# A change to a kernel

A Trainium2 kernel in Tile. Each change is traced through the code before it is run; then its result is given, and at the end why.

## The inputs

From the reference program:

~~~python
D_MODEL = 1024
BATCH = 1
SEQ = 2048
DEPTH = 1
DEC_BATCH = 8
DEC_SEQ = 4
PAST_LEN = 16384
PAGE_SIZE = 128
D_MIX = D_MODEL
GLA_HEADS = 4
GLA_DV = (D_MIX // 2) // GLA_HEADS
GLA_DK = GLA_DV // 2
GLA_KW = GLA_HEADS * GLA_DK
GLA_VW = GLA_HEADS * GLA_DV
GLA_GATE_RANK = 16
GLA_GATE_TAU = 16.0
SSD_INNER = D_MIX - GLA_VW
SSD_HEAD_DIM = 64
SSD_HEADS = SSD_INNER // SSD_HEAD_DIM
SSD_GROUPS = 2
SSD_STATE = 128
SSD_CONV = 4
SSD_CONV_CH = SSD_INNER + 2 * SSD_GROUPS * SSD_STATE
CHUNK = 64
MEM_LEN = 256
XA_HEADS = 4
XA_HEAD_DIM = D_MODEL // XA_HEADS
D_FF = -(-8 * D_MODEL // (3 * 256)) * 256
IN_SIZES = (GLA_KW, GLA_KW, GLA_VW, GLA_VW, GLA_GATE_RANK, SSD_INNER, SSD_CONV_CH, SSD_HEADS)
IN_COLS = sum(IN_SIZES)
EPS = 1e-6
kernel_name = 'hymba_gla_ssd_xmem_step'
~~~

The reference program's inputs, by name, type and shape:

~~~text
x_prompt: float32 [1, 2048, 1024]
x_sample: float32 [8, 4, 1024]
mem_prompt: float32 [1, 256, 1024]
state_gla: float32 [1, 8, 4, 64, 128]
state_ssm: float32 [1, 8, 8, 64, 128]
state_conv: float32 [1, 8, 3, 1024]
cache_mem_k: float32 [1, 8, 256, 4, 256]
cache_mem_v: float32 [1, 8, 256, 4, 256]
ln_mix_pre: float32 [1, 1024]
ln_mix_post: float32 [1, 1024]
w_in: float32 [1, 1024, 3096]
gla_gate_w2: float32 [1, 16, 256]
gla_gate_b: float32 [1, 256]
gla_norm_w: float32 [1, 128]
ssd_conv_w: float32 [1, 4, 1024]
ssd_conv_b: float32 [1, 1024]
ssd_dt_bias: float32 [1, 8]
ssd_A_log: float32 [1, 8]
ssd_D: float32 [1, 8]
ssd_norm_w: float32 [1, 512]
w_out: float32 [1, 1024, 1024]
ln_xa_pre: float32 [1, 1024]
ln_xa_post: float32 [1, 1024]
mem_norm_w: float32 [1, 1024]
w_xq: float32 [1, 1024, 1024]
w_xk: float32 [1, 1024, 1024]
w_xv: float32 [1, 1024, 1024]
w_xo: float32 [1, 1024, 1024]
ln_ffn_pre: float32 [1, 1024]
ln_ffn_post: float32 [1, 1024]
w_gate: float32 [1, 1024, 2816]
w_up: float32 [1, 1024, 2816]
w_down: float32 [1, 2816, 1024]
~~~

## The kernel

This version passes the check below. Parts that the changes do not touch are left out, as marked.

~~~python
from collections import deque
from contextlib import ExitStack
import numpy as np
import concourse.bass as bass
import concourse.tile as tile
from concourse import mybir
from concourse._compat import with_exitstack
from concourse.masks import make_identity
F32 = mybir.dt.float32
F32R = mybir.dt.float32r
I32 = mybir.dt.int32
AF = mybir.ActivationFunctionType
ALU = mybir.AluOpType
PSUM = bass.MemoryType.PSUM
ENGINES = {getattr(mybir.EngineType, n) for n in ("PE", "DVE", "Activation", "Pool", "SP")}
P = 128
D = 1024
KT = D // P
BT = 512
CH = 128
NS = 32
NR = 8
FF = 2816
FT = FF // P
EPS = 1e-6
MEM = 256
AHEAD = 40
COLS = dict(gmix=KT, gxa=KT, gff=KT, gmem=KT, gate_b=2, glaw=1, convw=32, convb=8, dtb=8, alog=8, Dh=8, D=4, ssd_w=4)
def f(ap):
    return ap.bitcast(F32)
@with_exitstack
def hymba_kernel(ctx: ExitStack, tc: tile.TileContext, a: dict, o: dict, dbg: dict | None = None):
# ... lines 33 to 35 left out
    NB = seq // BT
    NCH = BT // CH
    const = ctx.enter_context(tc.tile_pool(name="const", bufs=1))
    sctx = ctx.enter_context(ExitStack())
    samp = sctx.enter_context(tc.tile_pool(name="samp", bufs=1, side="right"))
    small = ctx.enter_context(tc.tile_pool(name="small", bufs=4))
    wctx = ctx.enter_context(ExitStack())
    wp = wctx.enter_context(tc.tile_pool(name="wp", bufs=2))
    mx = ctx.enter_context(tc.tile_pool(name="mx", bufs=4, space=PSUM))
    actx2 = ctx.enter_context(ExitStack())
    acc = actx2.enter_context(tc.tile_pool(name="acc", bufs=4, space=PSUM))
    def mxt():
        return mx.tile([P, 512], F32, name="mx")
    def acct():
        return acc.tile([P, 512], F32, name="acc")
    side, back = deque(), deque()
    def step(q):
        while q:
            try:
                next(q[0])
                return
            except StopIteration:
                q.popleft()
    def drain(q):
        while q:
            step(q)
    def last_on(engine):
        for i in reversed(nc.cur_bb.bb.instructions):
            if i.engine == getattr(mybir.EngineType, engine) and i.name.startswith("I-"):
                return i.name
    def keep_behind(i, name):
        tc.add_manual_dep(i.ins, name, mybir.DependencyInfo(mybir.DependencyClass.NoSync, mybir.DependencyReason.DATA), reason="order of issue")
    NJ = seq // 256
    mixT = tc.dram_tile([NJ, P, 2048], F32, name="mixT")
    def cload(name, shape, src, eng=None):
        t = const.tile(shape, F32, name=name)
        (eng or nc.scalar).dma_start(out=t, in_=src)
        return t
    ident = const.tile([P, P], F32, name="ident")
    make_identity(nc, ident)
    ones = const.tile([P, P], F32, name="ones")
    nc.vector.memset(ones, 1.0)
    epst = const.tile([P, 1], F32, name="epst")
    nc.vector.memset(epst, EPS)
    nhalf = const.tile([P, 8], F32, name="nhalf")
# ... lines 81 to 90 left out
    def wload(src, pieces=1, pool=None, raws=None):
        raw = (raws or wp).tile([P, 1024], F32, name="wraw", bufs=2)
        nc.sync.dma_start(out=raw, in_=src)
        hi, lo = ((pool or wp).tile([P, 1024], F32R, name=n, bufs=1 if pool else 3) for n in ("whi", "wlo"))
        w = 1024 // pieces
        with tc.high_priority(offset=AHEAD):
            for c in range(pieces):
                cs = slice(c * w, (c + 1) * w)
                last[0] = nc.scalar.activation(hi[:, cs], raw[:, cs], AF.Copy)
                nc.vector.tensor_tensor(lo[:, cs], raw[:, cs], f(hi)[:, cs], op=ALU.subtract)
        return raw, hi, lo
    def three(ps, wh, wl, ah, al, start, stop, more=False):
        nc.tensor.matmul(ps, lhsT=wh, rhs=ah, start=start, stop=False, skip_group_check=more)
        nc.tensor.matmul(ps, lhsT=wh, rhs=al, start=False, stop=False, skip_group_check=more)
        nc.tensor.matmul(ps, lhsT=wl, rhs=ah, start=False, stop=stop, skip_group_check=more)
    def rstd_of(ss, n, width, rows=P, cols=1):
        ms = small.tile([P, 8], F32, name="ms")
        nc.vector.tensor_scalar(ms[:rows, :cols], ss, 1.0 / width, EPS, op0=ALU.mult, op1=ALU.add)
        rs = small.tile([P, 8], F32, name=n)
        nc.gpsimd.tensor_tensor(out=rs[:rows, :cols], in0=ms[:rows, :cols], in1=nhalf[:rows, :cols], op=ALU.pow)
        return rs
    def fold(dst, ps):
        nc.vector.tensor_copy(dst, ps[0:32])
        for g in range(1, 4):
            nc.vector.tensor_tensor(dst, ps[32 * g:32 * g + 32], dst, op=ALU.add)
    def softplus(out, ps, pl, rows, n):
        w = 8 * n
        x = pl.tile([P, 32], F32, name="spx")[:rows, :w]
        nc.vector.tensor_tensor(x.rearrange("p (c h) -> p c h", h=8), ps.rearrange("p (c h) -> p c h", h=8),
                                dtb[:rows].unsqueeze(1).broadcast_to([rows, n, 8]), op=ALU.add)
        e = pl.tile([P, 32], F32, name="spe")[:rows, :w]
        nc.scalar.activation(e, x, AF.Abs)
        nc.scalar.activation(e, e, AF.Exp, scale=-1.0)
        s = pl.tile([P, 32], F32, name="sps")[:rows, :w]
# ... lines 125 to 128 left out
        p = pl.tile([P, 32], F32, name="spp")[:rows, :w]
# ... lines 130 to 135 left out
    def logsig(out, pss, t, w):
        for j, ps in enumerate(pss):
            nc.scalar.activation(t[:, j], ps[:, 0:w], AF.Abs, bias=gate_b[:, j:j + 1])
            nc.vector.tensor_scalar(out[:, j], ps[:, 0:w], gate_b[:, j:j + 1], 0.0, op0=ALU.add, op1=ALU.min)
        nc.scalar.activation(t, t, AF.Exp, scale=-1.0)
        nc.scalar.activation(t, t, AF.Ln, bias=1.0)
        nc.vector.tensor_tensor(out, out, t, op=ALU.subtract)
    s_xbc = samp.tile([P, 8, NR, 7], F32, name="s_xbc")
    s_z = samp.tile([P, 4, NS], F32, name="s_z")
    s_g = samp.tile([P, 4, NS], F32, name="s_g")
    s_q = samp.tile([P, 2, NS], F32, name="s_q")
    s_k = samp.tile([P, 2, NS], F32, name="s_k")
    s_sp = samp.tile([40, NS], F32, name="s_sp")
    svs = tc.dram_tile([NS, 512], F32, name="svs")
    lctx = ExitStack()
    pa1 = lctx.enter_context(tc.tile_pool(name="pa1", bufs=1, reuse_waits="tile"))
    actx = ExitStack()
    def right_pool(name):
        return actx.enter_context(tc.tile_pool(name=name, bufs=1, side="right", reuse_waits="tile"))
# ... lines 155 to 157 left out
    def silu(*tiles):
        for t in tiles:
            tc.keep_in_program_order(nc.scalar.activation(t, t, AF.Silu))
        tc.keep_in_program_order(nc.scalar.preload_act_table_set("natural_log_exp_and_others"))
    xst, rbs = {}, {}
    nxt = deque()
    def tokens(b):
        has_s = b == 0
        T = BT + (NS if has_s else 0)
        rcol = None
        if has_s:
            rb = pa1.tile([P, T], F32, name="rb")
            xt = pa1.tile([P, D], F32, name="xt")
            nc.scalar.dma_start(out=xt[:NS], in_=a["xs"])
            sss = small.tile([P, 8], F32, name="ss")
            nc.scalar.activation(xt[:NS], xt[:NS], AF.Square, accum_out=sss[:NS, 0:1])
            rss = rstd_of(sss[:NS, 0:1], "rs", D, rows=NS)
            dg = pa1.tile([P, P], F32, name="dg", bufs=2)
# ... lines 176 to 179 left out
            rcol = pa1.tile([P, 8], F32, name="rcol")
            nc.vector.tensor_copy(rcol[:NS, 4:5], rss[:NS, 0:1])
        ss = small.tile([P, 8], F32, name="ss")
        if has_s:
            xts = pa.tile([P, 4, D], F32, name="xc")
        for i in range(4):
            if has_s:
                xt = xts[:, i]
            else:
                xt = pa1.tile([P, D], F32, name="xt")
# ... lines 190 to 193 left out
        if not has_s:
            rb = pa1.tile([P, T], F32, name="rb")
# ... lines 196 to 200 left out
        for i in range(4):
            dg = pa1.tile([P, P], F32, name="dg", bufs=2)
# ... lines 203 to 208 left out
    def xload(b, kt):
        t = pa1.tile([P, BT], F32, name="xr", bufs=XR)
        nc.scalar.dma_start(out=t, in_=a["xT"][kt * P:(kt + 1) * P, b * BT:(b + 1) * BT])
        return t
    def activations(b):
        has_s = b == 0
        T = BT + (NS if has_s else 0)
        xh, xl = [], []
        sx = None
        if has_s:
            sx = pa1.tile([P, 8, NS], F32, name="sx")
# ... lines 220 to 222 left out
        if has_s:
            for c in range(4):
                t = pa.tile([P, 4, BT], F32, name=("z", "bd")[c // 2]) if c % 2 == 0 else t
# ... lines 226 to 228 left out
        for kt in range(KT):
            h = pa1.tile([P, T], F32R, name=f"xh{kt}")
            l = pa1.tile([P, T], F32R, name=f"xl{kt}")
# ... lines 232 to 252 left out
    w2s = pstate.tile([96, 256], F32R, name="w2s")
    onesr = pstate.tile([P, P], F32R, name="onesr")
# ... lines 255 to 259 left out
    ahead = const.tile([P, 8], F32, name="ahead")
    nc.scalar.activation(ahead, alog, AF.Exp)
    nc.vector.tensor_scalar(ahead, ahead, -1.0, None, op0=ALU.mult)
    triu = const.tile([P, P], F32, name="triu")
    nc.gpsimd.affine_select(out=triu, in_=ones, pattern=[[1, P]], compare_op=ALU.is_ge, fill=0.0, base=0, channel_multiplier=-1)
    maski = pstate.tile([P, P], I32, name="maski")
    nc.vector.tensor_copy(maski, triu)
    carry = pstate.tile([P, 8, 3], F32, name="carry")
    nc.vector.memset(carry, 0.0)
    Sg = pstate.tile([P, 2, P], F32, name="Sg")
    nc.vector.memset(Sg, 0.0)
    Ss = pstate.tile([P, 512], F32, name="Ss")
    nc.vector.memset(Ss, 0.0)
    bmask = pstate.tile([16, 8], F32, name="bmask")
    nc.vector.tensor_tensor(bmask, ident[:16, 0:8], ident[:16, 8:16], op=ALU.add)
    sps = pstate.tile([96, BT], F32R, name="sps")
    nc.gpsimd.memset(f(sps), 0.0)
    rmask = pstate.tile([P, BT], F32, name="rmask")
# ... lines 278 to 283 left out
    def memory():
      with ExitStack() as mctx:
        pm = mctx.enter_context(tc.tile_pool(name="pm", bufs=1, side="right"))
        def mt_(shape, name, dt=F32, bufs=1):
            return pm.tile(shape, dt, name=name, bufs=bufs)
# ... lines 289 to 291 left out
        def load(q):
            r = mt_([P, 2, MEM], "memr", bufs=2)
            nc.scalar.dma_start(out=r, in_=a["memT"][q * 2 * P:(q + 1) * 2 * P].rearrange("(k p) m -> p k m", p=P))
            raws.append(r)
        def parts(q):
            r = raws[q]
            for k in range(2):
                kt = 2 * q + k
                nc.scalar.activation(mh[:, kt], r[:, k], AF.Copy, scale=gmem[:, kt:kt + 1])
                nc.vector.scalar_tensor_tensor(ml[:, kt], r[:, k], gmem[:, kt:kt + 1], f(mh)[:, kt], op0=ALU.mult, op1=ALU.subtract)
# ... lines 302 to 337 left out
    gq = const.tile([P, KT], F32, name="gq")
    nc.vector.tensor_scalar(gq, gxa, 1.0 / 16, None, op0=ALU.mult)
    wX = tc.dram_tile([3, 4, P, 4, 512], F32, name="wX")
    def quad_sums(i, w):
        pa2 = late["pa2"]
        for u in range(4):
            for c in (slice(0, 256), slice(256, 512)):
                t = []
                for n in range(2):
                    r = pa2.tile([P, 512], F32, name="fold", bufs=2)
                    nc.gpsimd.dma_start(out=r.rearrange("p (k c) -> p k c", k=2), in_=w[n, u].rearrange("p (k c) -> p k c", k=2)[:, :, c])
                    t += [r[:, 0:256], r[:, 256:512]]
                r = pa2.tile([P, 2, MEM], F32, name="fraw")
# ... lines 351 to 362 left out
    def folds(which):
        pa2 = late["pa2"]
        def fold_qk(n, h, Kh, Kl):
# ... lines 366 to 372 left out
            for u in range(2):
                t = pa2.tile([P, 512], F32, name="fold", bufs=2)
# ... lines 375 to 379 left out
        def fold_vo(n, h, Vh, Vl):
            pss = [acct() for _ in range(2)]
            _, wh, wl = wload(a["w_xo"][n, h])
            for mt in range(2):
                for d in range(2):
                    ms = slice(mt * P, (mt + 1) * P)
                    three(pss[mt], Vh[:, d, ms], Vl[:, d, ms], wh[:, d * 512:(d + 1) * 512], wl[:, d * 512:(d + 1) * 512], d == 0, d == 1)
            for mt in range(2):
                t = pa2.tile([P, 512], F32, name="fold", bufs=2)
                nc.scalar.copy(t, pss[mt])
                nc.gpsimd.dma_start(out=wvo[n, h][:, mt], in_=t)
        out, fold_ = ((o["mk"], fold_qk), (o["mv"], fold_vo))[which]
        for h in range(4):
            us = slice(2 * h, 2 * h + 2)
            raw = pa2.tile([P, 2, MEM], F32, name="fraw")
            nc.gpsimd.dma_start(out=raw, in_=kv[which, us].rearrange("u p m -> p u m"))
            nc.gpsimd.dma_start(out=out[2 * h * P:2 * (h + 1) * P].rearrange("(u p) m -> p u m", p=P), in_=raw)
            hi, lo = (pa2.tile([P, 2, MEM], F32R, name=n) for n in ("fh", "fl"))
# ... lines 398 to 403 left out
    def block(b):
        has_s = b == 0
        T = BT + (NS if has_s else 0)
# ... lines 407 to 409 left out
        def beside(folds=True):
            step(side)
            step(nxt)
            if folds or "pa2" not in late:
                step(back)
        def pieces(pss):
            if has_s:
                return [(pss[0][:, 0:272], 0, 272, False), (pss[1][:, 0:240], 272, 512, False), (pss[1][:, 240:272], 0, 32, True)]
            return [(pss[0], 0, 512, False)]
        def fm(u):
            _, wh, wl = w_first.pop() if w_first else wload(a["w_in_fm"][u])
            pss = [mxt() if has_s and u == 2 else acct() for _ in segs]
            for kt in range(KT):
                k0 = kt * P
                for si, (n0, n1) in enumerate(segs):
                    three(pss[si][:, :n1 - n0], wh[:, k0:k0 + P], wl[:, k0:k0 + P], xh[kt][:, n0:n1], xl[kt][:, n0:n1],
                          kt == 0, kt == KT - 1)
                if kt == 3 and u > 1 and has_s:
                    step(back)
            return pieces(pss)
        def fm_narrow(u):
            raw = wp.tile([P, 1024], F32, name="wraw", bufs=2)
            nc.sync.dma_start(out=raw, in_=a["w_in_fm"][u])
            both = wp.tile([P, 1024], F32R, name="whi", bufs=3)
# ... lines 434 to 443 left out
        def keep(dst, pp, lo, hi, of_s):
            if has_s:
                r = rb[:, BT:T] if of_s else rb[:, lo:hi]
                if len(dst.shape) == 3:
                    pp, r = (t.rearrange("p (r t) -> p r t", t=4) for t in (pp, r))
                nc.vector.tensor_tensor(dst, pp, r, op=ALU.mult)
            else:
                nc.scalar.copy(dst, pp)
        xc_ = pa.tile([P, 8, BT], F32, name="xc")
        xc = [xc_[:, i] for i in range(8)]
        for i in range(8):
            pre = pa.tile([P, 3 + BT], F32, name="pre", bufs=2)
# ... lines 456 to 465 left out
        sp = pa.tile([40, BT], F32, name="sp")
# ... lines 467 to 475 left out
        dt = pa.tile([P, 32], F32, name="dt")
        lcl = pa.tile([P, 64], F32, name="lcl")
        lc, ll = lcl[:, 0:32], lcl[:, 32:64]
        wl_ = pa.tile([P, 96], F32, name="wl_")
        wdec, ell, elc = (wl_[:, 32 * i:32 * i + 32] for i in range(3))
        lcT = pa.tile([16, BT], F32, name="lcT")
        def decays():
# ... lines 483 to 486 left out
            dA = pa.tile([P, 32], F32, name="dA")
# ... lines 488 to 498 left out
            hl = pa.tile([P, NCH, 16], F32R, name="hl")
# ... lines 500 to 508 left out
        em = pa.tile([P, 2, NCH], F32, name="em")
        el = pa.tile([P, 2, NCH], F32, name="el")
        ebl = pa.tile([P, 2, NCH], F32, name="ebl")
        bb = pa.tile([P, 4, BT], F32, name="bd")
        dd = [(bb[:, j], bb[:, 2 + j]) for j in range(2)]
        def gates():
# ... lines 515 to 522 left out
            logsig(bb[:, 0:2], pss, pa.tile([P, 2, BT], F32, name="R"), BT)
# ... lines 524 to 534 left out
            Rs.append(pa.tile([P, 8, CH], F32R, name="R"))
# ... lines 536 to 562 left out
        def s_tm(dst, psv):
            fold(dst, psv)
            nc.vector.tensor_scalar(dst, dst, rcol[:NS, 4:5], None, op0=ALU.mult)
        def s_turn(dst, psv, t):
            s_tm(t, psv)
            ps = mxt()
            for j in range(4):
                nc.tensor.transpose(ps[:, j * NS:(j + 1) * NS], t[:, j * P:(j + 1) * P], ident[:NS, :NS])
            nc.vector.tensor_copy(dst, ps[:, 0:4 * NS].rearrange("p (j t) -> p j t", t=NS))
            yield
        def silus(dst, ps):
            for i in range(4):
                tc.keep_in_program_order(nc.scalar.activation(dst[:, i], ps[i], AF.Silu, scale=rcol[:, i:i + 1] if has_s else 1.0))
        pz, psv = tm(0)
        drain(side)
        z_ = pa.tile([P, 4, 512], F32, name="z")
        silus(z_, pz)
        tc.keep_in_program_order(nc.scalar.preload_act_table_set("natural_log_exp_and_others"))
        if has_s:
            side.append(s_turn(s_z, psv, pa.tile([P, 512], F32, name="xdt")[:NS]))
# ... lines 583 to 586 left out
            for i in range(2):
                am = late["pa2"].tile([P, 4, P], F32, name=f"attm{i}")
# ... lines 589 to 593 left out
        def turned(first, c, y):
# ... lines 595 to 597 left out
            if c % 2 == 0:
                mts[first] = pa2.tile([P, 2, 4, CH], F32, name="mt", bufs=2)
# ... lines 600 to 608 left out
        def ssd_first(c):
            cs = slice(c * CH, (c + 1) * CH)
            R = Rs[0]
            nc.gpsimd.tensor_tensor(out=R[0:16], in0=lcT[:, cs].unsqueeze(1).broadcast_to([16, 8, CH]),
                                    in1=bmask.unsqueeze(2).broadcast_to([16, 8, CH]), op=ALU.mult)
            M = pa.tile([P, 8, CH], F32, name="M")
# ... lines 615 to 617 left out
            xdt = pa.tile([P, 512], F32, name="xdt")
            nc.vector.tensor_tensor(v3(xdt), v3(px), dt[:, c * 8:(c + 1) * 8].unsqueeze(2).broadcast_to([P, 8, 64]), op=ALU.mult)
            xD = pa.tile([P, 512], F32, name="xD")
            nc.vector.tensor_tensor(v3(xD), v3(px), Dh.unsqueeze(2).broadcast_to([P, 8, 64]), op=ALU.mult)
            xw = pa.tile([P, 512], F32, name="xw")
# ... lines 623 to 626 left out
            Bt = pa.tile([P, 256], F32, name="Bt")
# ... lines 628 to 631 left out
            cbm = pa.tile([P, 2, CH], F32, name="cbm")
# ... lines 633 to 646 left out
        def ssd_second(c, M, xdt, xw, xD, Bt):
# ... lines 648 to 654 left out
            y = pa.tile([P, 512], F32, name="y")
# ... lines 656 to 665 left out
            ss = small.tile([P, 8], F32, name="ss")
            for g in range(2):
                junk = pa.tile([P, 256], F32, name="junk")
# ... lines 669 to 690 left out
        gt = pa2.tile([P, 4, 512], F32, name="gt")
        silus(gt, pg)
        tc.keep_in_program_order(nc.scalar.preload_act_table_set("natural_log_exp_and_others"))
        if has_s:
            side.appendleft(s_turn(s_g, psv, pa2.tile([P, 512], F32, name="v0")[:NS]))
# ... lines 696 to 698 left out
        q = pa2.tile([P, 2, BT], F32, name="q")
        k = pa2.tile([P, 2, BT], F32, name="k")
# ... lines 701 to 718 left out
        v = [pa2.tile([P, 512], F32, name=f"v{i}") for i in range(4)]
# ... lines 720 to 726 left out
        if has_s:
            s_v = pa.tile([P, 512], F32, name="xdt")[:NS]
# ... lines 729 to 733 left out
        def gla_first(c):
# ... lines 735 to 747 left out
            kt_ = pa2.tile([P, 256], F32, name="kt_")
            nc.scalar.copy(kt_, pk[:, 0:256])
            return am, kt_
        def gla_second(c, am, kt_):
            cs = slice(c * CH, (c + 1) * CH)
            Sp = pa2.tile([P, 2, P], F32, name="Sp")
# ... lines 754 to 773 left out
            ss = small.tile([P, 8], F32, name="ss")
# ... lines 775 to 793 left out
    def finish_a():
        nc.scalar.dma_start(out=o["conv_p"], in_=carry)
        nc.scalar.dma_start(out=o["gla_p"], in_=Sg)
        nc.scalar.dma_start(out=o["ssm_p"], in_=Ss)
        actx.close()
# ... lines 799 to 801 left out
    def sample_mixer():
      mixS, rsel, rmk = (sm2[n] for n in ("mixS", "rsel", "rmk"))
      with ExitStack() as mctx:
        pm = mctx.enter_context(tc.tile_pool(name="sm", bufs=1, side="right", reuse_waits="tile"))
        def mt_(shape, name, dt=F32, bufs=1):
            return pm.tile(shape, dt, name=name, bufs=bufs)
# ... lines 808 to 831 left out
        def stacked(shape, name, src, at, lo):
            t = mt_(shape, name, F32R)
            for g in at:
                nc.scalar.activation(t[32 * g:32 * g + 32], src, AF.Copy)
            nc.vector.tensor_tensor(t[32 * lo:32 * lo + 32], src, f(t)[0:32], op=ALU.subtract)
            return t
# ... lines 838 to 843 left out
            def load(r):
                if r < NR:
                    t = mt_(shape, name, bufs=3)
                    nc.sync.dma_start(out=t, in_=src[r])
                    got.append(t)
            def state(r):
                if r == 0:
                    load(0)
                load(r + 1)
                return got.popleft()
# ... lines 854 to 872 left out
        def sample_ssd():
# ... lines 874 to 906 left out
            R = mt_([8, 8, NS], "sR")
# ... lines 908 to 911 left out
            M = mt_([NS, 8, NS], "sM")
# ... lines 913 to 988 left out
        def sample_gla():
# ... lines 990 to 1036 left out
            ss = small.tile([P, 8], F32, name="ss")
# ... lines 1038 to 1064 left out
    def residual(parts, ss, rows, xs, of=None):
        st = small.tile([P, 8], F32, name="st", bufs=2)
        nc.vector.tensor_tensor(st[:rows, 0:1], ss[:rows, 0:1], ss[:rows, 1:2], op=ALU.add)
        rs = rstd_of(st[:rows, 0:1], "rs", D, rows=rows)
        for m, x, s in zip(parts, xs, of or parts):
            nc.vector.scalar_tensor_tensor(m[:rows], s[:rows], rs[:rows, 0:1], x[:rows], op0=ALU.mult, op1=ALU.add)
    def post_gain(pool, name, src, n, **kw):
        t = pool.tile([P, 512], F32, name=name, **kw)
        nc.scalar.dma_start(out=t, in_=a[src][:, n * 512:(n + 1) * 512].broadcast_to([P, 512]))
        return t
    half = lambda t: [t[:, 0:512], t[:, 512:1024]]
    def s_proj(units, act, out, ss, gain):
        got = deque()
        def load(i):
            if i < 8:
                w = ps_.tile([P, 1024], F32, name="sraw", bufs=4)
                nc.sync.dma_start(out=w, in_=units[i // 4, i % 4])
                got.append(w)
# ... lines 1083 to 1103 left out
    def s_T(src, gain, scale):
        t = ps_.tile([P, KT, NS], F32, name="sT", bufs=2)
        ps = mxt()
        for kt in range(KT):
            nc.tensor.transpose(ps[:, kt * NS:(kt + 1) * NS], src[:, kt * P:(kt + 1) * P], ident[:NS, :NS])
        pv = ps[:, 0:KT * NS].rearrange("p (k t) -> p k t", t=NS)
        if gain is not None:
            nc.vector.tensor_tensor(t, pv, gain.unsqueeze(2).broadcast_to([P, KT, NS]), op=ALU.mult)
        else:
            nc.vector.tensor_scalar(t, pv, scale, None, op0=ALU.mult)
        return t
    sv = {}
    ps_ = None
    def samples():
        nonlocal ps_
        yield from sample_mixer()
        with tc.tile_pool(name="ps", bufs=1, side="right", reuse_waits="tile") as ps_:
            for st in (s_mix, s_query, s_attend, s_out):
                yield from st()
    def s_mix():
        m = ps_.tile([NS, D], F32, name="s_h")
        ss = small.tile([P, 8], F32, name="s_sq", bufs=1)
        yield from s_proj(a["w_out"], sm2["mixS"], m, ss, "ln_mix_post")
        x = ps_.tile([NS, D], F32, name="s_x")
        nc.scalar.dma_start(out=x, in_=a["xs"])
        residual([m], ss, NS, [x])
        hn = ps_.tile([NS, D], F32, name="s_x")
        ss = small.tile([P, 8], F32, name="ss")
# ... lines 1132 to 1138 left out
    def s_query():
        q = ps_.tile([NS, D], F32, name="s_x")
        yield from s_proj(a["w_xq"], sv["hT"], q, None, None)
        yield
        sv["qT"] = s_T(q, None, 1.0 / 16)
        yield
    def s_attend():
# ... lines 1146 to 1148 left out
        def load(i):
            if i < 2 * NR:
                t = ps_.tile([P, 4, MEM], F32, name="sraw", bufs=4)
                nc.sync.dma_start(out=t, in_=a["cache_k"][i // 2].rearrange("p (h e) m -> p e h m", e=2)[:, i % 2])
                got.append(t)
# ... lines 1154 to 1156 left out
        for r in range(NR):
            qm = ps_.tile([P, KT, NS], F32, name="sqm", bufs=1)
# ... lines 1159 to 1166 left out
        nm = small.tile([P, 8], F32, name="nm")
        sm = small.tile([P, 8], F32, name="sm")
        nc.vector.tensor_reduce(nm[:, 0:1], psc[:, 0:MEM], axis=mybir.AxisListType.X, op=ALU.max, negate=True)
        p = ps_.tile([P, MEM], F32, name="sp_", bufs=1)
# ... lines 1171 to 1177 left out
        pT = ps_.tile([P, 8, NS], F32, name="spT", bufs=1)
# ... lines 1179 to 1181 left out
        def load(i):
            if i < 2 * NR:
                t = ps_.tile([P, D], F32, name="sraw", bufs=4)
                nc.sync.dma_start(out=t, in_=a["cache_v"][i // 2][:, i % 2])
                got.append(t)
# ... lines 1187 to 1189 left out
        for r in range(NR):
            pm_ = ps_.tile([P, 8, NS], F32, name="sqm", bufs=1)
# ... lines 1192 to 1199 left out
        ot = ps_.tile([P, MEM], F32, name="sp_", bufs=1)
# ... lines 1201 to 1205 left out
        so = ps_.tile([P, KT, NS], F32, name="sT", bufs=2)
# ... lines 1207 to 1209 left out
    def s_out():
        m = ps_.tile([NS, D], F32, name="s_x")
        ss = small.tile([P, 8], F32, name="s_sq", bufs=1)
        yield from s_proj(a["w_xo"], sv["oT"], m, ss, "ln_xa_post")
        residual([m], ss, NS, [sv["h"]])
        nc.scalar.dma_start(out=hXs, in_=m)
        yield
# ... lines 1217 to 1220 left out
    accA = ctx.enter_context(tc.tile_pool(name="accA", bufs=2, space=PSUM))
    accB = ctx.enter_context(tc.tile_pool(name="accB", bufs=1, space=PSUM))
    accC = ctx.enter_context(tc.tile_pool(name="accC", bufs=1, space=PSUM))
    pf, praw, pst = (ctx.enter_context(tc.tile_pool(name=n, bufs=1, reuse_waits="tile")) for n in ("pf", "praw", "pst"))
    rctx, xctx = (ctx.enter_context(ExitStack()) for _ in range(2))
    rp = ctx.enter_context(tc.tile_pool(name="rp", bufs=1, reuse_waits="tile"))
    rx = rctx.enter_context(tc.tile_pool(name="rx", bufs=1, reuse_waits="tile"))
    px = xctx.enter_context(tc.tile_pool(name="px", bufs=1, side="right", reuse_waits="tile"))
    RW = 1536
    pg = pd = samp2 = s_f = rd = None
    def rooms4():
        return rd or rx
    posts = []
    def tick():
        for g in list(posts):
            try:
                next(g)
            except StopIteration:
                posts.remove(g)
    NU = FT // 2
# ... lines 1241 to 1247 left out
    BLOCKS = [list(range(j, min(j + 3, NJ))) for j in range(0, NJ, 3)]
    PARTS = [(0, 3), (3, 4), (7, 4)]
    AT = {"C11": 0, "C12": 1, "C21": 2, "C22": 3}
    KEEP = {"p0": "C11", "p2": "C12", "p3": "C22"}
    def stage():
        return pst.tile([P, 1024], F32, name="st", bufs=3)
    chain, seen = {}, [None]
    def pin(loose=False):
        traced = nc.cur_bb.bb.instructions
        k = len(traced)
        new = []
        while k and traced[k - 1] is not seen[0]:
            k -= 1
            new.append(traced[k])
        for i in reversed(new):
            if loose or i.engine not in ENGINES or not i.name.startswith("I-"):
                continue
            if i.engine in chain:
                tc.add_manual_dep(i, chain[i.engine], mybir.DependencyInfo(mybir.DependencyClass.NoSync, mybir.DependencyReason.DATA), reason="order of issue")
            chain[i.engine] = i.name
        seen[0] = traced[len(traced) - 1]
    def sums(w, b1, b2, t):
        b = lambda t, i: t[:, i * w:(i + 1) * w]
        nc.vector.tensor_tensor(b(t, 0), b(b2, 0), b(b1, 0), op=ALU.subtract)
        nc.vector.tensor_tensor(b(t, 1), b(b2, 1), b(t, 0), op=ALU.subtract)
        yield
        nc.vector.tensor_tensor(b(b2, 0), b(b2, 1), b(b2, 0), op=ALU.subtract)
        nc.vector.tensor_tensor(b(b1, 1), b(b1, 1), b(t, 1), op=ALU.subtract)
    def pieces(w, b1, b2, t, dst):
        def put(i, t, at):
            nc.gpsimd.dma_start(out=dst(i), in_=t[:, at * w:(at + 1) * w])
        put(0, b1, 0)
        put(1, b1, 1)
        put(5, b2, 1)
        for _ in sums(w, b1, b2, t):
            put(3, t, 0)
            put(2, t, 1)
            yield
        put(4, b2, 0)
        put(6, b1, 1)
    def sample_chunk():
        cw = NS // 2
        w = 4 * cw
        t = [samp2.tile([P, 2 * w], F32, name=f"sx{i}") for i in range(3)]
        for half in range(2):
            h = pg.tile([P, D], F32, name="h", bufs=1)
# ... lines 1294 to 1296 left out
            ss = small.tile([P, 8], F32, name="ss")
# ... lines 1298 to 1309 left out
            nc.vector.tensor_tensor(t[half][:, 0:2 * w].rearrange("p (k t) -> p k t", t=cw), ps[:, 0:2 * w].rearrange("p (k t) -> p k t", t=cw),
                                    gff.unsqueeze(2).broadcast_to([P, KT, cw]), op=ALU.mult)
        yield from pieces(w, *t, lambda i: xps[i])
    def weight_sums(src, dst, u):
        b1, b2, t = (stage() for _ in range(3))
        for n, b in enumerate((b1, b2)):
            nc.sync.dma_start(out=b, in_=src(n))
        for _ in range(4):
            yield
        for _ in sums(512, b1, b2, t):
            nc.gpsimd.dma_start(out=dst[0][:, u], in_=t[:, 0:512])
            nc.gpsimd.dma_start(out=dst[1][:, u], in_=t[:, 512:1024])
            yield
        nc.gpsimd.dma_start(out=dst[2][:, u], in_=b2[:, 0:512])
        nc.gpsimd.dma_start(out=dst[3][:, u], in_=b1[:, 512:1024])
        yield
    TURN = [0, 1, 3, 2, 5, 4, 6]
    class Unit:
        def __init__(self, src, n):
            self.w = n * P
            self.q = src(praw.tile([P, 2048], F32, name="raw", bufs=2))
            self.t, self.got = {}, {}
        def op(self, out, x, y, o):
            t, q = self.t, self.q
            t[out] = pf.tile([P, 512], F32, name="sum", bufs=2)[:, 0:self.w].rearrange("p (k c) -> p k c", c=P)
            x, y = (q[i] if isinstance(i, int) else t[i] for i in (x, y))
            nc.vector.tensor_tensor(t[out], x, y, op=o)
        def hi(self, i):
# ... lines 1338 to 1348 left out
            s = pf.tile([P, 1024], F32R, name="s", bufs=4)
# ... lines 1350 to 1354 left out
    def unit_x(src, j):
        def load(raw):
            nc.sync.dma_start(out=raw, in_=src[j])
            v = raw.rearrange("p (h u e t) -> p h u e t", h=2, e=2, t=P)
            return [v[:, i // 2, :, i % 2] for i in range(4)]
        return Unit(load, 4)
    def unit_g(u, m):
        def load(raw):
            nc.sync.dma_start(out=raw, in_=a["w_gu"][m, u].rearrange("p q c -> p (q c)"))
            return [raw[:, i * 512:(i + 1) * 512].rearrange("p (k c) -> p k c", c=P) for i in range(4)]
        return Unit(load, 4)
    def unit_d(p, j):
        u0, n = PARTS[p]
        def load(raw):
            r = raw[:, 0:n * 512]
            nc.sync.dma_start(out=r, in_=aT[j][:, u0:u0 + n].rearrange("p u c -> p (u c)"))
            v = r.rearrange("p (u e h t) -> p u e h t", e=2, h=2, t=P)
            return [v[:, :, i % 2, i // 2] for i in range(4)]
        return Unit(load, n)
    made = [0]
    inside, spent = {}, set()
    class Pieces:
        def __init__(self, k, loads, w, ahead, wide=False):
            self.k, self.w, self.at, self.full, self.wide = k, w, {}, set(), wide
            self.flat = [(i, n + 1 == len(loads[i]), ld) for i in TURN for n, ld in enumerate(loads[i])]
            self.n, self.lo, self.q = 0, None, deque()
            for _ in range(ahead):
                self.load()
        def load(self):
            n = self.n + len(self.q)
            if n < len(self.flat):
                self.q.append(self.flat[n][2](stage()))
        def larger(self):
            if self.n == len(self.flat):
                return
            i, end, _ = self.flat[self.n]
            if i not in self.at:
                k = made[0] % 7
                if k in inside and inside[k] not in spent:
                    return
                made[0] += 1
                inside[k] = self.k, i
                r = rp.tile([P, 2 * RW], F32R, name=f"r{k}")
                if self.wide:
                    e = rooms4().tile([P, 1024], F32R, name=f"e{k}")
# ... lines 1400 to 1406 left out
            def smaller():
                nc.vector.tensor_tensor(lo, v, f(hi), op=ALU.subtract)
                if end:
                    self.full.add(i)
                self.load()
            self.lo = smaller
        def smaller(self):
            if self.lo:
                self.lo()
                self.lo = None
        def step(self):
            self.larger()
            self.smaller()
        def done(self):
            return self.n == len(self.flat)
        def moving(self, i, k):
            if self.wide:
                return [r[k // 2][:, k % 2 * 512:(k % 2 + 1) * 512] for r in self.at[i]]
            return [r[:, k * self.w:(k + 1) * self.w] for r in self.at[i]]
    def pieces_w(k, w, t, u0, n):
        wd = lambda h, e: w[h, u0:u0 + n, :, e * 512:(e + 1) * 512].rearrange("u p c -> p u c")
        ts = lambda i: t[i][:, u0:u0 + n]
        srcs = [wd(0, 0), wd(0, 1), ts(1), ts(0), ts(2), wd(1, 1), ts(3)]
        def part(i, k0, k1):
            def load(t):
                v = t[:, 0:(k1 - k0) * 512]
                nc.sync.dma_start(out=v.rearrange("p (k c) -> p k c", c=512), in_=srcs[i][:, k0:k1])
                return v, lambda r: r[k0 // 2] if n == 4 else r[:, k0 * 512:k1 * 512]
            return load
        cuts = [(0, 2), (2, n)] if n > 2 else [(0, n)]
        return Pieces(k, [[part(i, *c) for c in cuts] for i in range(7)], 512, 3, n == 4)
    def pieces_g(k, blk):
        js = BLOCKS[blk]
        n = len(js)
        ws = NS // 2 if blk == len(BLOCKS) - 1 else 0
        w = n * P + ws
        by = lambda r: r[:, 0:4 * w].rearrange("p (k w) -> p k w", w=w)
        def part(i, n0, n1):
            def load(t):
                v = t[:, 0:(n1 - n0) * 512]
                nc.sync.dma_start(out=v.rearrange("p (j c) -> p j c", c=512), in_=xp[i, js[n0]:js[n0] + n1 - n0].rearrange("j p c -> p j c"))
                return v.rearrange("p (j k c) -> p k j c", k=4, c=P), lambda r: by(r)[:, :, n0 * P:n1 * P].rearrange("p k (j c) -> p k j c", c=P)
            return load
        def sample_part(i):
            def load(t):
                v = t[:, 0:4 * ws]
                nc.sync.dma_start(out=v, in_=xps[i])
                return v.rearrange("p (k c) -> p k c", c=ws), lambda r: by(r)[:, :, n * P:w]
            return load
        cuts = [(0, 2), (2, n)] if n > 2 else [(0, n)]
        return Pieces(k, [[part(i, *c) for c in cuts] + ([sample_part(i)] if ws else []) for i in range(7)], w, 2 if k == XG else 3)
    gain = {}
    later = []
    def gain_row(pool, src):
        gain[src] = pool.tile([P, D], F32, name="ga")
        nc.sync.dma_start(out=gain[src], in_=a[src].broadcast_to([P, D]))
    def rows(j, m):
        return slice((2 * j + m) * P, (2 * j + m + 1) * P)
    def add_rows(t, src):
        nc.gpsimd.dma_start(out=t, in_=src, accum_op=ALU.add)
    def rstd_rows(ss):
        st = small.tile([P, 8], F32, name="sq3", bufs=4)
        nc.vector.tensor_tensor(st[:, 0:1], ss[:, 0:1], ss[:, 1:2], op=ALU.add)
        return rstd_of(st[:, 0:1], "rs", D)
    def scaled(y, rs, ga):
        nc.vector.scalar_tensor_tensor(y, y, rs[:, 0:1], ga, op0=ALU.mult, op1=ALU.mult)
    def pause(n):
        for _ in range(n):
            yield
    def quads(j, post, squares):
        y, ss, both = {}, {}, {}
        def ev(name, ps):
            m, n = divmod(AT[KEEP.get(name, name)], 2)
            if m not in y:
                y[m] = px.tile([P, D], F32, name="y", bufs=5)
                if squares:
                    ss[m] = small.tile([P, 8], F32, name="sq2", bufs=8)
# ... lines 1484 to 1492 left out
            if name in ("C12", "C21"):
                posts.append(post(j, m, y[m], ss.get(m), both))
        return ev
    def turned(u, by=None):
# ... lines 1497 to 1509 left out
    def after_rows(j, m, y, ss, ga, x):
        yield
        if x is not None:
            u = px.tile([P, D], F32, name="u", bufs=4)
# ... lines 1514 to 1518 left out
        if x is None:
            add_rows(y, hX[rows(j, m)])
            yield from pause(6)
        else:
            yield
            nc.vector.tensor_tensor(y, y, u, op=ALU.add)
        nc.gpsimd.dma_start(out=(hX if x is not None or j + 1 == NJ else o["y"])[rows(j, m)], in_=y)
        if x is not None:
            yield
        s2 = small.tile([P, 8], F32, name="ss")
# ... lines 1529 to 1533 left out
        if x is None:
            u = px.tile([P, D], F32, name="u", bufs=4)
# ... lines 1536 to 1538 left out
    def after_mix(j, m, y, ss, _):
        u = yield from after_rows(j, m, y, ss, "ln_mix_post", a["x"])
        yield
        turned(u)
        yield
        nc.gpsimd.dma_start(out=xq[j][:, m * D:(m + 1) * D], in_=u)
    def after_scores(j, m, y, *_):
        yv = y.rearrange("p (h m) -> p h m", m=MEM)
        sm = small.tile([P, 8], F32, name="sm")
        nm = small.tile([P, 8], F32, name="nm")
# ... lines 1549 to 1556 left out
        u = px.tile([P, D], F32, name="u", bufs=4)
# ... lines 1558 to 1568 left out
    def after_values(j, m, y, ss, both):
        u = yield from after_rows(j, m, y, ss, "ln_xa_post", None)
        yield
        turned(u, gff)
        both[m] = u
        yield
        def put(i, t, at):
            nc.gpsimd.dma_start(out=xp[i, j], in_=t[:, at * 512:(at + 1) * 512])
# ... lines 1577 to 1581 left out
        t, b1 = stage(), both[0]
        for _ in sums(512, b1, u, t):
            put(3, t, 0)
            put(2, t, 1)
            yield
        put(6, b1, 1)
        put(4, u, 0)
    there = [0]
    def evac_gate(sg, w):
        def ev(name, ps):
            i = AT[KEEP.get(name, name)]
            if i not in sg:
                sg[i] = pg.tile([P, 384], F32, name="sg", bufs=5)
            t = sg[i][:, 0:w]
            if name in KEEP:
                nc.scalar.copy(t, ps[:, 0:w])
            elif name == "C21":
                nc.scalar.activation(t, ps[:, 0:w], AF.Silu)
            else:
                nc.vector.tensor_tensor(t, ps[:, 0:w], t, op=ALU.add)
                later.append(lambda: nc.scalar.activation(t, t, AF.Silu))
        return ev
    def evac_up(sg, w, blk, u):
        t3 = {}
        js = BLOCKS[blk]
        n = len(js)
        og = pg.tile([P, 1536], F32, name="og")[:, 0:n * 512].rearrange("p (j q c) -> p j q c", q=4, c=P)
        by = lambda x: x[:, 0:n * P].rearrange("p (j c) -> p j c", c=P)
        def ev(name, ps):
            if name in KEEP:
                t = t3[KEEP[name]] = pg.tile([P, 384], F32, name="t", bufs=3)
# ... lines 1613 to 1628 left out
    def after_down(j, m, y, ss):
        yield
        rs = rstd_rows(ss)
        yield
        scaled(y, rs, gain["ln_ffn_post"])
        yield
        nc.gpsimd.dma_start(out=o["y"][rows(j, m)], in_=y, accum_op=ALU.add)
# ... lines 1636 to 1648 left out
    def evac_d(p, j, y, h):
        final = p == len(PARTS) - 1
        ss = [small.tile([P, 8], F32, name="sq2", bufs=8) for _ in range(2)] if final else None
        def ev(name, ps):
            m, n = divmod(AT[KEEP.get(name, name)], 2)
            if m not in y:
                y[m] = pd.tile([P, D], F32, name="y", bufs=6)
            t = half(y[m])[n]
            if not final and (name in KEEP or name == "C21"):
                nc.scalar.copy(t, ps)
            else:
                nc.vector.tensor_tensor(t, ps, t, op=ALU.add)
            if name in KEEP:
                return
            if h and name == "C22":
                nc.scalar.activation(mxt(), t, AF.Square, accum_out=ss[m][:, n:n + 1])
                nc.vector.tensor_tensor(t, t, half(gain["ln_ffn_post"])[n], op=ALU.mult)
            elif final and not (h and name == "C21"):
                later.append(lambda: nc.scalar.activation(mxt(), t, AF.Square, accum_out=ss[m][:, n:n + 1]))
            if name in ("C12", "C21"):
# ... lines 1669 to 1675 left out
    def samples_down():
        ss = small.tile([P, 8], F32, name="s_sq", bufs=1)
        places = [(n, range(u, min(u + 2, NU))) for n in range(2) for u in range(0, NU, 2)]
        got = deque()
        def load(i):
            if i < len(places):
                n, us = places[i]
                got.append([])
                for c, u in enumerate(us):
                    w = f(rd.tile([P, 1024], F32R, name=f"e{2 * (i % 3) + c}"))
                    nc.sync.dma_start(out=w, in_=a["w_down"][n, u])
                    got[-1] += [(2 * u + k, w[:, k * 512:(k + 1) * 512]) for k in range(2)]
# ... lines 1688 to 1690 left out
        for i, (n, us) in enumerate(places):
            yield from pause(3)
            while us[-1] >= there[0]:
                yield
# ... lines 1695 to 1703 left out
            if n == 0:
                m = pd.tile([P, D], F32, name="m")[:NS]
# ... lines 1706 to 1713 left out
        h = pd.tile([P, D], F32, name="y", bufs=6)[:NS]
# ... lines 1715 to 1720 left out
        yield
    passes = [(kind, 0, list(range(NJ))) for kind in "osv"]
    passes += [("g", b, [(u, m) for u in range(NU) for m in range(2)]) for b in range(len(BLOCKS))]
    passes += [("d", p, list(range(NJ))) for p in range(len(PARTS))]
    RATES = {"o": (0, 9), "s": (0, 9), "v": (0, 0), "g": (6, 4), "d": (0, 10)}
    rate, due = [0, 0], [0, 0]
    aux = deque()
    flat2 = lambda w: w.rearrange("n u p k c -> n u p (k c)")
    work = [(k, g, len(gs) - n) for k, (_, _, gs) in enumerate(passes) for n, g in enumerate(gs)]
    begins = [n == 0 or work[n - 1][0] != k for n, (k, _, _) in enumerate(work)]
    XG, GD = 3, 3 + len(BLOCKS)
    def pieces_of(k):
        kind, i, _ = passes[k]
        if kind == "g":
            return pieces_g(k, i)
        if kind == "d":
            return pieces_w(k, a["w_down"], wT, *PARTS[i])
        return pieces_w(k, *{"o": (a["w_out"], wX[0]), "s": (flat2(wqk), wX[1]), "v": (flat2(wvo), wX[2])}[kind], 0, 4)
    units = {}
    def load_unit(n):
        if n < len(work):
            k, g, _ = work[n]
            kind, i, _ = passes[k]
            units[n] = unit_g(*g) if kind == "g" else unit_d(i, g) if kind == "d" else unit_x({"o": mixT, "s": xq, "v": pT}[kind], g)
    def enter(k):
        nonlocal pg, pd
        kind, i, _ = passes[k]
        rate[:] = RATES[kind]
        if kind == "o":
            gain_row(px, "ln_mix_post")
            for u in range(4):
                aux.append(weight_sums(lambda n, u=u: flat2(wqk)[n, u], wX[1], u))
# ... lines 1753 to 1755 left out
        if kind == "v":
            gain_row(px, "ln_xa_post")
        if kind == "g":
            if i == 0:
                rctx.close()
                pg = fctx.enter_context(tc.tile_pool(name="pg", bufs=1, reuse_waits="tile"))
                pg.tile([P, 1536], F32, name="og")
            for u in range(NU):
                if u % (len(BLOCKS) - 1) == i:
                    aux.append(weight_sums(lambda n, u=u: a["w_down"][n, u], wT, u))
            if i + 1 == len(BLOCKS):
                aux.append(samples_down())
        if kind == "d" and i == 0:
            fctx.close()
            pd = ctx.enter_context(tc.tile_pool(name="pd", bufs=1, reuse_waits="tile"))
            pd.tile([P, D], F32, name="m")
            pd.tile([P, D], F32, name="ga")
    def leave_attention():
        nonlocal samp2, s_f
        xctx.close()
        samp2 = ctx.enter_context(tc.tile_pool(name="samp2", bufs=1, side="right", reuse_waits="tile"))
        sm2["mixS"] = samp2.tile([P, 8, NS], F32, name="mixS")
        sm2["rsel"] = samp2.tile([NS, NR], F32, name="rsel")
        sm2["rmk"] = samp2.tile([P, NR, NR, 4], F32, name="rmk")
        s_f = samp2.tile([P, FT, 2, NS // 2], F32, name="s_f")
        back.append(samples())
        back.append(sample_chunk())
    def before_loads(k):
        nonlocal rd
        kind, i, _ = passes[k]
        if kind != "g" or i + 1 < len(BLOCKS):
            drain(aux)
        if kind == "g" and i + 2 == len(BLOCKS):
            pin()
            drain(back)
            pin(True)
            rd = ctx.enter_context(tc.tile_pool(name="rd", bufs=1, side="right", reuse_waits="tile"))
    order = []
    for n, (k, _, _) in enumerate(work):
        first = [(n, 0)]
        if n:
            first.insert(0 if begins[n] and k in (XG, GD) else 1, (n - 1, 6))
        order += first + [(n, i) for i in TURN[1:6]]
    order.append((len(work) - 1, 6))
    NAMES = {0: "p0", 1: "C11", 2: "p2", 3: "p3", 4: "C22", 5: "C12", 6: "C21"}
    fctx = ctx.enter_context(ExitStack())
    seen[0] = nc.cur_bb.bb.instructions[len(nc.cur_bb.bb.instructions) - 1]
    ahead_ = 4
    lo = [None]
    def part(e):
        if lo[0]:
            lo[0]()
            lo[0] = None
            n, i = order[e - 1]
            if i == 6:
                load_unit(n + 2)
        if e < len(order):
            n, i = order[e]
            lo[0] = units[n].hi(i)
# ... lines 1815 to 1817 left out
    for e in range(7):
        now.step()
        if e < ahead_:
            part(e)
    evs, banks, held, ys = {}, {}, {}, {}
    for e, (n, i) in enumerate(order):
        k, g, left = work[n]
        kind, b, gs = passes[k]
        if i == 0:
            cur = n
            if begins[n]:
                if coming:
                    now, coming = coming, None
# ... lines 1831 to 1837 left out
            elif kind == "d":
                h = {}
                if n + 1 == len(work):
                    for m in range(2):
                        h[m] = stage()
                        nc.sync.dma_start(out=h[m], in_=hX[rows(g, m)])
                evs[n] = evac_d(b, g, ys.pop(n, {}), h)
            else:
                evs[n] = quads(g, *{"o": (after_mix, True), "s": (after_scores, False), "v": (after_values, True)}[kind])
            if left == 2 and k + 1 < len(passes):
                before_loads(k)
                coming = pieces_of(k + 1)
        if i == 2 and n + 1 < len(work) and passes[work[n + 1][0]][:2] == ("d", len(PARTS) - 1):
            ys[n + 1] = {}
            for m in range(2):
                ys[n + 1][m] = pd.tile([P, D], F32, name="y", bufs=6)
                nc.sync.dma_start(out=ys[n + 1][m], in_=yp[work[n + 1][1]][:, m * D:(m + 1) * D])
        nt = PARTS[b][1] if kind == "d" else 4
        w = held[n].w
        if i == 0:
            banks[n, "A"] = accA.tile([P, 512], F32, name="accA")
        if i == 1:
            banks[n, "B"] = accB.tile([P, 512], F32, name="accB")
        if i == 3:
            banks[n, "C"] = accC.tile([P, 512], F32, name="accC")
# ... lines 1863 to 1867 left out
        for kt in range(nt):
            ks = slice(kt * P, (kt + 1) * P)
            three(ps[:, 0:w], sh[:, ks], sl[:, ks], *held[n].moving(i, kt), start and kt == 0, kt == nt - 1, not start)
        if left == 1:
            spent.add((k, i))
        evs[n](NAMES[i], ps)
        todo, later[:] = list(later), []
        for fn in todo:
            fn()
        part(e + ahead_)
        p = coming if work[cur][2] == 1 else now if begins[cur] else None
        if p:
            p.larger()
        tick()
        if p:
            p.smaller()
        if kind == "d" or not coming and now.done() and (k != XG or samp2):
            due[1] += rate[1]
            while due[1] >= 10:
# ... lines 1887 to 1893 left out
        pin(True)
        if samp2 is None and k == XG and not posts:
            leave_attention()
    while posts:
# ... lines 1898 to 1900 left out
def _fm(w):
    k, n = w.shape
    return np.ascontiguousarray(w.reshape(k // P, P, n // P, P).transpose(2, 1, 0, 3)).reshape(n // P, P, k)
def _tm(w):
    k, n = w.shape
    return np.ascontiguousarray(w.reshape(k // 256, 2, P, n // 512, 512).transpose(3, 0, 2, 1, 4)).reshape(n // 512, k // 256, P, 1024)
def _quads(w):
    k, n = w.shape
    return np.ascontiguousarray(w.reshape(2, k // 256, P, n // 256, 2, P).transpose(3, 2, 4, 0, 1, 5)).reshape(n // 256, P, 4, k // 2)
def _cols(g):
    return np.ascontiguousarray(g.reshape(-1, P).T)
# ... lines 1912 to 1942 left out
def out_shapes(seq):
    return {
        "y": (seq, D), "ys": (NS, D), "gla_p": (P, 2, P), "ssm_p": (P, 512), "conv_p": (P, 8, 3), "mk": (D, MEM), "mv": (D, MEM),
        "gla_s": (NR, P, 2, P), "ssm_s": (NR, P, 512), "conv_s": (P, 8, NR, 3),
    }
def unlay(r, seq):
    return (
        r["y"].reshape(1, seq, D), r["ys"].reshape(NR, 4, D),
        r["gla_p"].transpose(1, 0, 2).reshape(1, 1, 4, 64, P), r["ssm_p"].T.reshape(1, 1, 8, 64, P),
        r["conv_p"].transpose(2, 1, 0).reshape(1, 1, 3, D), r["mk"].T.reshape(1, 1, MEM, 4, 256), r["mv"].T.reshape(1, 1, MEM, 4, 256),
        r["gla_s"].transpose(0, 2, 1, 3).reshape(1, NR, 4, 64, P), r["ssm_s"].transpose(0, 2, 1).reshape(1, NR, 8, 64, P),
        r["conv_s"].transpose(2, 3, 1, 0).reshape(1, NR, 3, D),
    )
def kernel(**inputs):
    import concourse.bacc as _bacc
    from concourse.bass_utils import run_bass_kernel_spmd as _run
    inputs = {k: np.asarray(v) for k, v in inputs.items()}
    seq = inputs["x_prompt"].shape[1]
    nc = _bacc.Bacc("TRN2", target_bir_lowering=False, num_devices=1)
    arrays, ins, outs = {}, {}, {}
    for name, v in layout(inputs).items():
        arr = np.ascontiguousarray(v)
        arrays[f"in_{name}_dram"] = arr
        ins[name] = nc.dram_tensor(f"in_{name}_dram", arr.shape, mybir.dt.from_np(arr.dtype), kind="ExternalInput").ap()
    for name, shape in out_shapes(seq).items():
        outs[name] = nc.dram_tensor(f"out_{name}_dram", shape, F32, kind="ExternalOutput").ap()
# ... lines 1969 to 1974 left out
~~~

## The check

Each version is built for the chip and then run in the instruction-level simulator with its race detector on. The run must end, and the outputs must be finite and agree with the reference within bounds. A version can fail by a data race, a semaphore race, a deadlock, NaN or inf, wrong values, a read of memory that it has not written, or a refusal by the build. The simulator fills memory that was never written with NaN and refuses most reads of bytes that still belong to an earlier tile. Tile gives a tile its slot at its first write; tiles of one tag take their slots in the order in which the code first writes them, while other ready work may be reordered; a deadlock over slots is found when the kernel is built.

## Change 1, to the kernel above

~~~diff
--- before.py
+++ after.py
@@ -1454,7 +1454,7 @@
                 return v.rearrange("p (k c) -> p k c", c=ws), lambda r: by(r)[:, :, n * P:w]
             return load
         cuts = [(0, 2), (2, n)] if n > 2 else [(0, n)]
-        return Pieces(k, [[part(i, *c) for c in cuts] + ([sample_part(i)] if ws else []) for i in range(7)], w, 2 if k == XG else 3)
+        return Pieces(k, [[part(i, *c) for c in cuts] + ([sample_part(i)] if ws else []) for i in range(7)], w, 3)
     gain = {}
     later = []
     def gain_row(pool, src):
@@ -1517,6 +1517,8 @@
         yield
         scaled(y, rs, gain[ga])
         if x is None:
+            if j + 1 == NJ:
+                yield from pause(8)
             add_rows(y, hX[rows(j, m)])
             yield from pause(6)
         else:
@@ -1579,7 +1581,7 @@
             put(0, u, 0)
             return
         put(5, u, 1)
-        t, b1 = stage(), both[0]
+        t, b1 = px.tile([P, D], F32, name="u", bufs=4) if j + 5 >= NJ else stage(), both[0]
         for _ in sums(512, b1, u, t):
             put(3, t, 0)
             put(2, t, 1)
@@ -1847,7 +1849,7 @@
             if left == 2 and k + 1 < len(passes):
                 before_loads(k)
                 coming = pieces_of(k + 1)
-        if i == 2 and n + 1 < len(work) and passes[work[n + 1][0]][:2] == ("d", len(PARTS) - 1):
+        if n + 1 < len(work) and passes[work[n + 1][0]][:2] == ("d", len(PARTS) - 1) and i == (0 if begins[n + 1] else 2):
             ys[n + 1] = {}
             for m in range(2):
                 ys[n + 1][m] = pd.tile([P, D], F32, name="y", bufs=6)
~~~

### Trace

1. The diff, in order.
 - `pieces_g` passes ahead 3 rather than 2 when `k == XG`: pool `pst`, tag "st", 3 slots, and sync loads of `xp`.
 - `after_rows` with `x is None` and `j + 1 == NJ` yields 8 more times before `add_rows(y, hX[...])`.
 - `after_values` takes `t` from `px` tag "u" (4 slots) when `j + 5 >= NJ`, otherwise from `stage()`.
 - The prefetch of `ys` from `yp` into `pd` tag "y" (6 slots) moves from i == 2 to i == 0 when unit n+1 begins the last d pass.

2. Numbers. seq 2048 gives NJ = 8 and BLOCKS [0,1,2], [3,4,5], [6,7]. Pass v is k = 2, XG = 3, GD = 6. In pass v `left == 2` falls at j = 6, i = 0, product 42 counted from the pass start. Unit j, for j < 7, evaluates C12 at 7j+5 and C21 at 7j+8 (the next unit's product 0 comes first).

3. Which loads does ahead 3 add at construction? `flat` goes by TURN with cuts (0,2),(2,3): xp[0,0:2], xp[0,2], then the new xp[1,0:2]. The last reads j = 0 and 1, whose m = 1 posts start at products 8 and 15. Visible pauses in `after_rows` and `after_values` come to roughly 13 to 16 ticks (some lines are left out), so those puts are traced by about 31, before 42. Later loads run one piece earlier, from product 49 on, and read only j <= 2, which starts at 22 and is traced by about 40. The DRAM order is kept.

4. Do three held "st" slots block anyone? Coming's pieces are first consumed when `work[cur][2] == 1`, product 49. A `stage()` in `after_values` between would be a fourth tile. Unit j = 3 reaches it near 29+15 = 44, and j >= 3 now uses `px`. Unit j = 2 reaches it near 37, before 42. Were j = 2 later than estimated, its first write would wait for piece 0; piece 0 reads xp[0,0:2] and writes an r tile freed by v's matmuls, neither of which needs that `t`. No cycle either way. `weight_sums` is drained by `drain(aux)` before `pieces_of`, and afterwards runs only when `now.done()`.

5. Is the new `t` legal? `px.tile([P, D])` is 128 x 1024 F32, the same shape as `stage()`. `sums` writes columns 0:512, then 512:1024, before each put reads them. All VectorE operands are SBUF tiles starting at partition 0, so the Trainium skill's quadrant hazard does not arise. Tag, shape and 4 slots match the other "u" calls, so no space is added. The name `px` inside `ssd_first` is a separate local.

6. Can tag "u" deadlock? One unit's first writes are u(m=0), u(m=1), t. From u's allocation to `t` there are two printed yields plus a short hidden stretch; the next unit's u(m=0) comes about 4 ticks after u(m=1), its u(m=1) about 7. So `t` is third, or fourth behind u(m=0, j+1): four slots suffice. The next allocation waits for unit j to finish, which then needs no further u. `pin(True)` adds no order edges in this loop, so a waiting write does not pin that work.

7. The pause for j = 7. Both m posts get 8 ticks, so m = 0 still sets `both[0]` before m = 1 reads it. `rs` is already used by `scaled`; no later y of `px` is asked for. `leave_attention` needs `not posts`, now nearer product 30 of XG's 154; `drain(back)` comes only near the end of block 1. `px` closes after the last use of `t`.

8. The `ys` prefetch. At n = last unit of d pass 1, `ys` holds j = 0 of `yp`, stored by that pass seven units earlier (store lines left out). Is there a slot cycle? The order becomes y(n-1) twice, ys twice, y(n) twice: six. The ys tiles take slots of y(n-3), y(n)'s those of y(n-2), all finished by traced work. Even were an extra `h` from `samples_down` to shift this by one, y(n)[1], written at i = 3, would wait for y(n-1)[0], whose work precedes it. Sync loads queued behind ys wait on none of these stores' successors.

9. Does `ys.pop(n, {})` still find its entry? The entry is made at (n,0), the pop is at (n+1,0); other units keep i == 2. Yes.

10. Weighing: the riskiest access is `t` in tag "u", closed by `bufs=4` and the order in step 6; next the third early `stage()` load, closed by the `j + 5 >= NJ` test. No fault was found; hidden yields leave some doubt. The forecast is a pass.

Verdict before the run: it passes the check (chance of passing: 86 in 100).

### Result

The version passed the check. It also gave the right result on a Trainium2 chip.

## Why change 1 passed

A near version deadlocked:

~~~text
DeadlockException: Deadlock detected!
Tile raw_13045 (needed by I-13046, InstDMACopy from kernel.py::1363) is waiting for a slot of tag 'raw' (without tag= or offset=, a tile's tag is its name) of pool 'praw' (bufs=2); all of that tag's slots are held by raw_12593, raw_12816.
Tile st_12921 (needed by I-12922, InstTensorTensor from kernel.py::1271) is waiting for a slot of tag 'st' (without tag= or offset=, a tile's tag is its name) of pool 'pst' (bufs=3); all of that tag's slots are held by st_12846, st_12848, st_12850.
If the tiles on a line above must be live at the same time, raise bufs= for their tag or give some of them another tag.
[cut]
~~~

From that version to this one:

~~~diff
--- before.py
+++ after.py
@@ -1582,5 +1582,5 @@
             return
         put(5, u, 1)
-        t, b1 = px.tile([P, D], F32, name="u", bufs=4) if j + 3 >= NJ else stage(), both[0]
+        t, b1 = px.tile([P, D], F32, name="u", bufs=4) if j + 5 >= NJ else stage(), both[0]
         for _ in sums(512, b1, u, t):
             put(3, t, 0)
~~~

The place most easily broken is the "st" tag of `pst`, which has three slots. With `w, 3)` the Pieces for XG claims all three at product 42 of pass v, and consumption begins only at product 49, when `work[cur][2] == 1`. Any `stage()` traced between is a fourth tile. Unit j = 3 reaches `t` near product 44.

The near version wrote `j + 3 >= NJ`, so j = 3 and 4 still called `stage()`. Its message shows this: st_12921, needed by an InstTensorTensor (by its line, 1271, the first subtraction of `sums`), waits behind st_12846, st_12848 and st_12850, whose three ids lie close together, likely the three loads.

Those slots free only after `larger` and `smaller` have read the loads, and `larger` writes r tiles that v's last matmuls release. By its line, 1363, raw_13045 is a load of `unit_g`; it waits for two older raw tiles, likely those of v's units 6 and 7, so unit 6, whose sums `op` makes on VectorE, had not finished reading its raw tile. Likely that work stood behind the stuck subtraction in VectorE's order: `pin()` without `True` adds such edges, and a call of it in the main loop would be in the left-out lines.

`j + 5 >= NJ` sends j >= 3 to tag "u" of `px`, with four slots. The deciding rule, that a tile gets its slot at its first write and waits when its tag's slots are held, comes from the check's description and the message. The chip run also passed.

The trace in hindsight. Step 4 decided it: three loads fill "st" from product 42, j = 3 asks near 44, and "j >= 3 now uses `px`".

One part of step 4 is false: if j = 2 came late, "No cycle either way". The near run shows that a fourth "st" tile behind three filled slots deadlocks; the r tile depends on v's matmuls, which likely wait on VectorE work ordered behind that tile's first write. What protects j = 2 is its date, about 22 + 15 = 37, before 42. Step 6's "so a waiting write does not pin that work" does not follow either: `pin(True)` adds no edges, but lines 1887 to 1893 of the loop are left out, and in the near run the raw tiles of earlier units stayed held while the subtraction waited. That date, and the spacing in step 6, rest on left-out lines of `after_rows` and `after_values`. The passing run shows that neither deadlocks in this kernel, nor does the slot order of `ys` in step 8, whose stores are also left out; it does not confirm the product numbers.

To carry over. When a change prefetches enough to fill every slot of a tag, list each other user of that tag traced between the prefetch and the reading of its last piece (each read loads the next one), and check that the condition moving users to another tag covers all of them.
